# A change to a kernel

A Trainium2 kernel in Tile. Each change is traced through the code before it is run; then its result is given, and at the end why.

## The inputs

From the reference program:

~~~python
D_MODEL = 1024
BATCH = 1
SEQ = 1024
DEPTH = 2
CHUNK = 64
Q_BLOCK = 128
A_HEADS = 8
A_HEAD_DIM = 64
A_WIDTH = A_HEADS * A_HEAD_DIM
IDX_HEADS = 8
IDX_DIM = 64
TOPK_MAX = 256
B_WIDTH = 512
B_GROUPS = 8
SHORT_CONV = 3
C_WIDTH = 512
POOL_WINDOWS = (2, 4, 8, 16)
C_GROUPS = len(POOL_WINDOWS)
C_GROUP_DIM = C_WIDTH // C_GROUPS
D_HEADS = 8
D_NOPE = 64
D_ROPE = 32
D_V = 64
Q_LORA = 384
KV_LORA = 256
ROPE_BASE = 10000.0
D_FF = 2816
FFN_CONV = 3
LN_EPS = 1e-5
RMS_EPS = 1e-6
DN_ALPHA = (2 * DEPTH) ** 0.25
DN_BETA = (8 * DEPTH) ** -0.25
NEG = -1e30
EVEN_SIZES = (A_WIDTH, A_WIDTH, A_WIDTH, IDX_HEADS * IDX_DIM, IDX_DIM, IDX_HEADS,
              B_WIDTH, B_WIDTH, B_WIDTH)
EVEN_IN = sum(EVEN_SIZES)
EVEN_OUT = A_WIDTH + B_WIDTH
ODD_SIZES = (C_WIDTH, Q_LORA, KV_LORA, D_ROPE)
ODD_IN = sum(ODD_SIZES)
ODD_OUT = C_WIDTH + D_HEADS * D_V
N_EVEN = (DEPTH + 1) // 2
N_ODD = DEPTH // 2
kernel_name = "hybrid_streaming_dsa_shortconv_pool_mla"
~~~

The reference program's inputs, by name, type and shape:

~~~text
x: float32 [1, 1024, 1024]
c: float32 [1, 1024]
ada_w: float32 [2, 1024, 6144]
ada_b: float32 [2, 6144]
ln_mix_g: float32 [2, 1024]
ln_mix_b: float32 [2, 1024]
ln_ffn_g: float32 [2, 1024]
ln_ffn_b: float32 [2, 1024]
ev_w_in: float32 [1, 1024, 3656]
ev_conv_w: float32 [1, 3, 512]
ev_w_out: float32 [1, 1024, 1024]
od_w_in: float32 [1, 1024, 1184]
pool_w: float32 [1, 4, 128, 128]
pool_scale: float32 [1, 512]
q_norm_g: float32 [1, 384]
w_uq: float32 [1, 384, 768]
kv_norm_g: float32 [1, 256]
w_ukv: float32 [1, 256, 1024]
od_w_out: float32 [1, 1024, 1024]
ffn_w_up: float32 [2, 1024, 5632]
ffn_conv_w: float32 [2, 3, 5632]
ffn_w_down: float32 [2, 2816, 1024]
~~~

## The kernel

This version passes the check below. Parts that the changes do not touch are left out, as marked.

~~~python
import numpy as np
from contextlib import ExitStack
from copy import copy
from itertools import chain
import concourse.bass as bass
import concourse.tile as tile
from concourse import mybir
from concourse._compat import with_exitstack
F32 = mybir.dt.float32
F32R = mybir.dt.float32r
I32 = mybir.dt.int32
BF16 = mybir.dt.bfloat16
# ... lines 13 to 15 left out
PSUM = bass.MemoryType.PSUM
P = 128
D = 1024
S = 1024
KD = D // P
# ... lines 21 to 26 left out
LN_EPS = 1e-5
# ... lines 28 to 30 left out
LOWEST = -3e38
# ... lines 32 to 58 left out
def _chan(v):
    v = np.asarray(v)
    return np.ascontiguousarray(v.reshape(-1, P).T)
def layout(inp):
    a = {}
    inp = {k: np.asarray(v) for k, v in inp.items()}
    a["xT"] = np.ascontiguousarray(inp["x"][0].T).reshape(KD, P, S)
    a["cT"] = _chan(inp["c"][0])
    a["ada_w"] = np.ascontiguousarray(
        inp["ada_w"].reshape(DEPTH, D, 6, KD, P).transpose(0, 2, 3, 4, 1)
    )
    a["c_row"] = np.ascontiguousarray(np.broadcast_to(inp["c"], (P, D)))
    a["ada_0"] = np.ascontiguousarray(
        inp["ada_w"][0, :, : 2 * D].reshape(KD, P, 2, KD, P).transpose(3, 1, 0, 2, 4)
# ... lines 73 to 171 left out
    a["c_qs"] = np.ascontiguousarray(
        np.repeat((64 ** -0.5 / slopes).reshape(4, 2), 64, axis=1).T.astype(f)
# ... lines 174 to 187 left out
    a["c_mask"] = mk.reshape(32, 2 * S)
    return a
@with_exitstack
def trunk(ctx, tc, t, out):
    nc = tc.nc
    V, A, G, T = nc.vector, nc.scalar, nc.gpsimd, nc.tensor
    def pool(name, bufs=1, side="left", space=None):
        if space is not None:
            return tc.tile_pool(name=name, bufs=bufs, space=space, reuse_waits="tile")
        return tc.tile_pool(name=name, bufs=bufs, side=side, reuse_waits="tile")
    cpool = ctx.enter_context(pool("const"))
    wpool = ctx.enter_context(pool("w", bufs=3))
    mm = ctx.enter_context(pool("mm", bufs=4, space=PSUM))
    dram = ctx.enter_context(tc.tile_pool(name="dram", bufs=1, space=bass.MemoryType.DRAM))
    ctx.enter_context(tc.manual_schedule(engines={mybir.EngineType.PE}))
    clock = [0.0]
    later = []
    def spend(us):
        clock[0] += us
    def defer(delay, fn):
        later.append((clock[0] + delay, len(later), fn))
        later.sort(key=lambda e: e[0])
    def tick():
        while later and later[0][0] <= clock[0]:
            later.pop(0)[2]()
    def drain():
        while later:
            later.pop(0)[2]()
    def load(dst, src, eng=None):
        (eng or nc.sync).dma_start(dst, src)
    def const(name, shape, dt=F32, src=None):
        c = cpool.tile(shape, dt, name=name)
        load(c, t[src or name])
        return c
    def bank(name):
        return mm.tile([P, HALF], F32, tag="mm", name=name)
    aux = [None]
    def bank2(name):
        return aux[0].tile([P, S], F32, tag="s", name=name)
    def bank_aux(name):
        return aux[0].tile([P, HALF], F32, tag="aux", name=name)
    def half(hf):
        return slice(hf * HALF, (hf + 1) * HALF)
    def split(hi, lo, src, lo_eng="dve"):
        A.copy(hi, src)
        (V if lo_eng == "dve" else G).tensor_tensor(lo, src, hi.bitcast(F32), ALU.subtract)
    def fetch(src, name):
        raw = wpool.tile([P, 1024], F32, tag="raw", name=f"raw_{name}", bufs=2)
        load(raw[:, : src.shape[-1]], src)
        return raw
    def divide(raw, n, name, lo_eng="dve"):
        hi = wpool.tile([P, 1024], F32R, tag="whi", name=f"whi_{name}")
        lo = wpool.tile([P, 1024], F32R, tag="wlo", name=f"wlo_{name}")
        split(hi[:, :n], lo[:, :n], raw[:, :n], lo_eng=lo_eng)
        return hi[:, :n], lo[:, :n]
    def weights(src, name, lo_eng="dve"):
        raw = fetch(src, name)
        with tc.high_priority(offset=AHEAD):
            return divide(raw, src.shape[-1], name, lo_eng)
    def mm3(ps, w, x, start, stop, more=False):
        (wh, wl), (xh, xl) = w, x
        T.matmul(ps, lhsT=wh, rhs=xh, start=start, stop=False, skip_group_check=more)
        T.matmul(ps, lhsT=wh, rhs=xl, start=False, stop=False, skip_group_check=more)
        T.matmul(ps, lhsT=wl, rhs=xh, start=False, stop=stop, skip_group_check=more)
        spend(3 * max(ps.shape[-1], 60) / 2400.0)
    def project(ps, w, m, xs, stop=True):
        n = len(xs)
        for k in range(n):
            o = slice(k * m, (k + 1) * m)
            mm3(ps, (w[0][:, o], w[1][:, o]), xs[k], k == 0, stop and k == n - 1)
        tick()
    ident = const("ident", [P, P], src="c_id")
    ones = wpool.tile([P, 1024], F32, tag="raw", name="ones", bufs=2)[:, :2]
    V.memset(ones, 1.0)
    ones_r = cpool.tile([P, 2], F32R, name="ones_r")
    V.tensor_copy(ones_r, ones)
    cT = wpool.tile([P, 1024], F32, tag="raw", name="cT", bufs=2)[:, :KD]
    load(cT, t["cT"])
    ln = const("ln", [P, 8 * DEPTH * 4])
    cond = cpool.tile([P, KD], F32, name="cond")
# ... lines 268 to 273 stand in the diff
    def columns(hi, lo, n):
        ps = bank("cs")
        for j in range(n):
            for x in (hi, lo):
                T.matmul(
                    ps[:, 2 * j : 2 * j + 2],
                    lhsT=x[:, j * P : (j + 1) * P],
                    rhs=ones_r,
                    start=x is hi,
                    stop=x is lo,
                )
        spend(0.06 * n)
        return ps[:, : 2 * n].rearrange("p (a b) -> p a b", b=2)[:, :, 0]
    def bias_of(l, p):
        b = p.tile([P, 6, KD], F32, name=f"ada_b{l}", bufs=1)
        load(b, t["ada_b"][:, l * 48 : l * 48 + 48].rearrange("p (a b) -> p a b", b=KD))
        return b
    def set_mod(l, part, c, ps, bias):
        m_ = mod[l][:, part, c]
        V.tensor_tensor(m_, ps, bias[:, part, c], ALU.add)
        if part % 3:
            V.tensor_scalar(m_, m_, 1.0, None, ALU.add)
    class Modulation:
        def __init__(self, tp, bp, l, parts, n, bufs, cond=None, raws=()):
            self.bp, self.bias = bp, bias_of(l, bp)
            self.tp, self.l, self.n, self.bufs, self.raws = tp, l, n, bufs, raws
            self.todo = [(part, j) for part in parts for j in range(KD)]
            if cond is None:
                self.cond = tp.tile([P, D], F32, tag="cond", name=f"cond_row{l}", bufs=1)
                load(self.cond, t["c_row"])
                A.activation(self.cond, self.cond, AF.Silu)
            else:
                self.cond = cond
                load(raws[0], t["c_row"])
                A.activation(self.cond, raws[0], AF.Silu)
            self.done = 0
        def step(self):
            if self.done == len(self.todo):
                return
            part, j = self.todo[self.done]
            l, n = self.l, self.n
            if j == 0:
                self.acc = self.bp.tile([P, KD, D // n], F32, tag="mod_acc", name="mod_acc", bufs=2)
            for e in range(D // n):
                o = slice(e * n, (e + 1) * n)
                if self.raws:
                    raw = self.raws[(self.done + 1) % len(self.raws)]
                else:
                    raw = self.tp.tile([P, n], F32, tag="mod_raw", name="mod_raw", bufs=self.bufs)
                load(raw, t["ada_w"][l, part, j][:, o])
                V.tensor_tensor_reduce(
                    out=raw, in0=raw, in1=self.cond[:, o], scale=1.0, scalar=0.0,
                    op0=ALU.mult, op1=ALU.add, accum_out=self.acc[:, j, e : e + 1],
                )
            self.done += 1
            if j == KD - 1:
                a = self.acc
                for e in range(1, D // n):
                    V.tensor_tensor(a[:, :, 0], a[:, :, 0], a[:, :, e], ALU.add)
                set_mod(l, part, slice(0, KD), a[:, :, 0], self.bias)
    def lnp(which, l):
        o = (which * DEPTH + l) * 8
        return ln[:, o : o + 8]
    def affine(name, l, mix, ml, mp):
        g, b = (lnp(0, l), lnp(1, l)) if mix else (lnp(2, l), lnp(3, l))
        f = cpool.tile([P, 4, KD], F32, tag="affine", name=name, bufs=2)
        V.tensor_scalar(f[:, 0], g, ALPHA, None, ALU.mult)
        V.tensor_scalar(f[:, 1], b, ALPHA, None, ALU.mult)
        V.tensor_tensor(f[:, 2], g, mod[ml][:, mp + 1], ALU.mult)
        V.tensor_tensor(f[:, 3], b, mod[ml][:, mp + 1], ALU.mult)
        V.tensor_tensor(f[:, 3], f[:, 3], mod[ml][:, mp], ALU.add)
        return f
    xa_dram = dram.tile([2, KD, P, HALF], F32, name="xa_dram")
    class Stream:
        def __init__(self, name, norm=True):
            self.s = ExitStack()
            hp = self.s.enter_context(pool(f"h_{name}", side="right"))
            self.t = [hp.tile([P, 2, KD, HALF], F32R, name=f"h_{name}_{i}") for i in range(2)]
            self.name, self.n = name, ExitStack()
            if norm:
                self.r = self.n.enter_context(pool(f"r_{name}", bufs=10, side="right"))
                self.open_norm("0")
        def open_norm(self, e):
# ... lines 357 to 362 stand in the diff
            self.order = ["u0", "rawg", "cond", "u0", "mod_raw", "rawg", "u1", "u1"]
        def row(self, tag, name, dt=F32):
            if tag == "mod_raw":
                return [self.rows.tile([P, HALF], dt, tag=tag, name=name, bufs=2) for _ in "01"]
            w = S + 2 if tag[0] == "u" else S
            x = self.rows.tile([P, w], dt, tag=tag, name=name, bufs=1 if tag == "cond" else 2)
            return [x[:, half(e)] for e in range(2)]
        def spare(self, name, dt=F32):
            if not self.left[dt]:
                self.left[dt] = self.row(self.order[0], name, dt)
                self.order.append(self.order.pop(0))
            return self.left[dt].pop(0)
        def xs(self, hf):
            return [(self.t[hf][:, 0, k], self.t[hf][:, 1, k]) for k in range(KD)]
        def close_norm(self):
            self.n.close()
        def close(self):
            self.n.close()
            self.s.close()
    SQUARES = [(f"sq{e}", "ln_sq", 1) for e in range(2)] + [
        (tag, "ln_sq") for tag in ("sq", "sq", "xo", "xo", "h32", "h32")
    ]
    class Norm:
        def __init__(self, st, hf, gate, first=False, r=None, acc=None):
            self.st, self.hf, self.gate, self.first = st, hf, gate, first
            self.r = r or [None] * KD
            self.c, self.end = slice(0, HALF), False
            self.acc = self.tile("acc", "ln_acc") if acc is None else acc
        def part(self, c):
            nm = copy(self)
            nm.c = c
            nm.r = [x[:, c] for x in self.r]
            nm.acc = nm.tile("acc", "ln_acc")
            return nm
        def tile(self, tag, name, bufs=None):
            n = self.c.stop - self.c.start
            return self.st.tmp.tile([P, HALF], F32, tag=tag, name=name, bufs=bufs)[:, :n]
        def residual(self, dt, ps):
            xa = self.st.tmp.tile([P, HALF], F32, tag="xa", name="xa")
            if self.first:
                load(xa, t["xT"][dt, :, half(self.hf)])
                G.tensor_scalar(xa, xa, ALPHA, 0.0, ALU.mult, ALU.add)
            else:
                load(xa, xa_dram[self.hf, dt])
            self.r[dt] = self.st.r.tile([P, HALF], F32, tag="r", name="r")
            self.gated(dt, ps, xa)
        def more(self, dt, ps):
            self.gated(dt, ps, self.r[dt])
        def gated(self, dt, ps, x):
            with tc.high_priority(offset=AHEAD):
                V.scalar_tensor_tensor(
                    self.r[dt], ps, self.gate[:, dt : dt + 1], x, ALU.mult, ALU.add
                )
        def add(self, n, order=range(KD)):
            r = self.r[order[n]]
            if n:
                eng = V if self.end and n >= KD - 1 else G
                with tc.high_priority(offset=AHEAD):
                    eng.tensor_tensor(self.acc, self.r[order[0]] if n == 1 else self.acc, r, ALU.add)
        def finish(self, f, h, dst=None, keep=False, delays=(3.0, 9.0)):
            self.f, self.h, self.dst, self.keep, self.delays = f, h, dst, keep, delays
            defer(delays[0], self.mean)
        def mean(self):
            r = self.r
            mean = bank_aux("ln_mean")[:, : self.c.stop - self.c.start]
            T.matmul(mean, lhsT=self.st.ones, rhs=self.acc, start=True, stop=True)
            spend(0.85)
            if self.end:
                self.sq = []
                with tc.high_priority(offset=AHEAD):
                    for dt in range(KD):
                        V.tensor_tensor(r[dt], r[dt], mean, ALU.subtract)
                        self.sq.append(self.tile(*SQUARES[dt]))
                        A.activation(self.sq[dt], r[dt], AF.Square)
                self.var()
                return
            acc = [self.tile(f"sq{e}", "ln_sq", 1) for e in range(2)]
            with tc.high_priority(offset=2 * AHEAD):
                for dt in range(KD):
                    V.tensor_tensor(r[dt], r[dt], mean, ALU.subtract)
                    e = dt % 2
                    if dt < 2:
                        A.activation(acc[e], r[dt], AF.Square)
                    else:
                        sq = self.tile("sq", "sq")
                        A.activation(sq, r[dt], AF.Square)
                        (G if e else V).tensor_tensor(acc[e], acc[e], sq, ALU.add)
            self.sq = acc
# ... lines 451 to 470 stand in the diff
                        xo, r[dt], f[:, 0, dt : dt + 1], f[:, 1, dt : dt + 1], ALU.mult, ALU.add
                    )
                else:
                    A.activation(
                        xo, r[dt], AF.Identity, bias=f[:, 1, dt : dt + 1],
                        scale=f[:, 0, dt : dt + 1],
                    )
                if self.h is None:
                    load(self.dst[dt, :, half(hf)][:, self.c], xo)
                    continue
                load(xa_dram[hf, dt], xo)
                h32 = r[dt] if self.keep else self.tile("h32", "h32")
                G.tensor_scalar(
                    h32, r[dt], f[:, 2, dt : dt + 1], f[:, 3, dt : dt + 1], ALU.mult, ALU.add
                )
                split(self.h.t[hf][:, 0, dt], self.h.t[hf][:, 1, dt], h32)
    class Early:
        def __init__(self, wsrc, k0, gate, first, ysplit, pool):
            self.pool = pool
            self.wsrc, self.k0, self.gate, self.first, self.ysplit = wsrc, k0, gate, first, ysplit
            self.steps = [(0, dt) for dt in range(KD)]
            self.loaded, self.ready = [], []
        def fetch(self):
            if not self.steps:
                return
            hf, dt = self.steps.pop(0)
            raw = self.pool.tile([P, 1024], F32, tag="raw", name=f"raw_{self.wsrc}_e", bufs=2)
            load(raw[:, :HALF], t[self.wsrc][dt][:, self.k0 * P : (self.k0 + 4) * P])
            load(raw[:, HALF:], t["xT"][dt, :, half(hf)] if self.first else xa_dram[hf, dt])
            self.loaded.append((hf, dt, raw))
        def prepare(self):
            if not self.loaded:
                return
            hf, dt, raw = self.loaded.pop(0)
            hi = wpool.tile([P, 1024], F32R, tag="whi", name=f"whi_{self.wsrc}_e")
            lo = wpool.tile([P, 1024], F32R, tag="wlo", name=f"wlo_{self.wsrc}_e")
            split(hi[:, :HALF], lo[:, :HALF], raw[:, :HALF])
            if self.first:
                G.tensor_scalar(raw[:, HALF:], raw[:, HALF:], ALPHA, 0.0, ALU.mult, ALU.add)
            self.ready.append((hf, dt, raw, hi, lo))
        def product(self):
            if self.ready:
                hf, dt, raw, hi, lo = self.ready[0]
                self.ps = bank("early")
                project(self.ps, (hi, lo), P, self.xs)
        def store(self):
            if self.ready:
                hf, dt, raw, hi, lo = self.ready.pop(0)
                xa, ps = raw[:, HALF:], self.ps
                V.scalar_tensor_tensor(xa, ps, self.gate[:, dt : dt + 1], xa, ALU.mult, ALU.add)
                load(xa_dram[hf, dt], xa)
        def stages(self):
            self.fetch()
            yield
            yield
            while self.loaded or self.ready:
                if self.loaded[0][1] == 0:
                    self.xs = []
                    yield from self.ysplit(self.loaded[0][0], self.xs)
                self.prepare()
                self.fetch()
                yield
                yield
                self.product()
                yield
                self.store()
                yield
    def out_proj(st, wsrc, k0, ysplit, gate, f, first):
        for hf in range(2):
            ks = range(8) if hf else range(k0, k0 + 4)
            xs = ysplit(hf, ks)
            nm = Norm(st, hf, gate, first and hf)
            held = []
            for dt in range(KD):
                src = t[wsrc][dt][:, ks[0] * P : (ks[-1] + 1) * P]
                w = weights(src, f"{wsrc}_{hf}_{dt}", lo_eng="pool" if hf else "dve")
                ps = bank("oproj")
                if hf == 0 and dt < 2:
                    project(ps, w, P, xs[:-1], stop=False)
                    held.append((dt, ps, w))
# ... lines 551 to 555 left out
                for e, ps, w in held:
                    if w is not None:
                        o = slice((len(xs) - 1) * P, len(xs) * P)
# ... lines 559 to 563 left out
    class Ffn:
# ... lines 565 to 586 left out
        def activate(self, pr, hf, us):
            y = []
            for n, (c, u) in enumerate(zip((pr, NPAIR + pr), us)):
                y.append(self.cv.tile([P, HALF], F32, tag=f"cv{n}", name="cv"))
                A.activation(y[n], u[:, 0:HALF], AF.Copy, scale=self.taps[:, c, 0:1])
                for k in (1, 2):
                    V.scalar_tensor_tensor(
                        y[n], u[:, k : k + HALF], self.taps[:, c, k : k + 1], y[n],
                        ALU.mult, ALU.add,
                    )
            A.activation(y[1], y[1], AF.Silu)
            V.tensor_tensor(y[0], y[0], y[1], ALU.mult)
# ... lines 599 to 638 left out
        def part(self, ps, w, xs, ks):
            for n, k in enumerate(ks):
                o = slice(k * P, (k + 1) * P)
# ... lines 642 to 646 left out
        def sums(self):
            st = self.st
            self.t1 = []
            for k in range(4):
# ... lines 651 to 653 left out
                G.tensor_tensor(b11, b[:, 0, k], b[:, 1, k], ALU.add)
                G.tensor_tensor(b21, b[:, 0, k + 4], b[:, 1, k + 4], ALU.add)
                t1 = st.tmp.tile([P, HALF], F32, tag=("xa", "acc")[k // 2], name="t1")
# ... lines 657 to 659 left out
                G.tensor_tensor(b21, b21, b22, ALU.subtract)
# ... lines 661 to 694 left out
        def prepare(self, n, name):
# ... lines 696 to 703 left out
            c0, c1 = slice(0, m), slice(m, 2 * m)
            with tc.high_priority(offset=AHEAD):
                s1, s2 = (tmp.tile([P, HALF], F32, tag="s", name="s", bufs=2)[:, :m] for _ in "12")
                G.tensor_tensor(s1, g[:, c0], g[:, c1], ALU.add)
                G.tensor_tensor(s2, s1, v[:, c0], ALU.subtract)
# ... lines 709 to 713 left out
                G.tensor_tensor(g[:, c0], v[:, c0], g[:, c0], ALU.subtract)
                G.tensor_tensor(v[:, c1], v[:, c1], s2, ALU.subtract)
# ... lines 716 to 720 left out
        def product(self, ps, w, b, start):
            n = len(b)
            for k in range(n):
                o = slice(k * P, (k + 1) * P)
# ... lines 725 to 729 left out
        def strassen(self):
# ... lines 731 to 734 left out
            first, second = slice(2, HALF + 2), slice(HALF + 2, S + 2)
# ... lines 736 to 820 left out
        def inputs(self, k, raw):
# ... lines 822 to 824 left out
            with tc.high_priority(offset=AHEAD):
                for n in range(4):
                    load(raw[n], self.z[len(REST) + k + n // 2 * 8, :, half(n % 2)])
                G.tensor_tensor(raw[1], raw[3], raw[1], ALU.subtract)
        def operands(self, k, which=slice(0, 7)):
            b11, t3, b21, b22 = self.raws[k]
            src = {"b11": b11, "b21": b21, "b22": b22, "t2": b11, "t1": b22, "t3": t3, "t4": b21}
            with tc.high_priority(offset=AHEAD):
                for e in SETS[which]:
                    x = self.at[k][e]
                    split(x[:, 0], x[:, 1], src[e], "pool" if e in POOLED[k] else "dve")
                    if e == "b11":
                        G.tensor_tensor(b11, t3, b11, ALU.add)
                    elif e == "b22":
                        G.tensor_tensor(b22, b22, b11, ALU.subtract)
                        G.tensor_tensor(b21, b21, b11, ALU.subtract)
# ... lines 841 to 844 left out
        def add(self, hf, dt, ps):
            r = self.res[hf][dt]
            with tc.high_priority(offset=2 * AHEAD):
                V.scalar_tensor_tensor(r, ps, self.gate[:, dt : dt + 1], r, ALU.mult, ALU.add)
        def down(self):
# ... lines 850 to 879 left out
            for n, (d, ks) in enumerate(UNITS):
# ... lines 881 to 884 left out
                if new:
                    self.operands(new, slice(0, 5))
# ... lines 887 to 902 left out
                if new:
                    self.operands(new, slice(5, 7))
# ... lines 905 to 923 left out
        def sum(self, n):
            if n == 0:
                acc = self.cv.tile([P, HALF], F32, tag="cv0", name="ln_acc")
                self.nm = Norm(self.st, 0, self.gate, r=self.res[0], acc=acc)
# ... lines 928 to 943 left out
        def left_weights(self, n, room):
            for i in range(4):
                with tc.high_priority(offset=AHEAD):
# ... lines 947 to 950 left out
                    c = slice(i % 2 * 2 * P, i % 2 * 2 * P + 2 * P)
# ... lines 952 to 956 left out
        def plain_product(self, ps, w, hf, dt, c=slice(0, HALF)):
# ... lines 958 to 963 left out
        def rest(self):
# ... lines 965 to 972 left out
            if last:
                parts = [nm.part(slice(o, o + 256)) for o in (0, 256)]
# ... lines 975 to 982 left out
    def ffn(l, st, gate, f, dst, between=None):
        Ffn(l, st, gate, f, dst, between)
    class Unit:
# ... lines 986 to 1005 left out
        def invert(self):
            self.rs = self.tmp.tile([P, 1], F32, tag="rs", name="rs", bufs=8)
            V.reciprocal(self.rs, self.ss)
        def normalise(self):
            pr = self.pr[:, : self.w]
            G.tensor_scalar(pr, pr, self.rs, 0.0, ALU.mult, ALU.add)
        def transpose(self):
            self.pt = []
            for c in range(0, self.i + 1, 4):
                m = min(4, self.i + 1 - c)
                pt = bank("pt")
                for j in range(m):
                    T.transpose(
                        pt[:, j * P : (j + 1) * P], self.pr[:, (c + j) * P : (c + j + 1) * P], ident
                    )
                spend(0.11 * m)
# ... lines 1022 to 1034 left out
        def values(self):
# ... lines 1036 to 1042 left out
            for j in range(self.i + 1):
                e = slice(1 if j == self.i else 0, 2)
# ... lines 1045 to 1047 left out
                T.matmul(
# ... lines 1049 to 1051 left out
                T.matmul(
# ... lines 1053 to 1055 left out
                spend(2 * ps.shape[-1] / 2400.0)
# ... lines 1057 to 1088 left out
    def scores(ps, i, qhl, khl, rows):
        qc = slice(i * P, (i + 1) * P)
# ... lines 1091 to 1100 left out
    def stack(dst, src, c, scale=None):
        for n in range(2):
            own, rest = slice(64 * n, 64 * n + 64), slice(64 - 64 * n, 128 - 64 * n)
            A.copy(dst[n][own, c], src[own])
            V.tensor_tensor(dst[n][rest, c], src[own], dst[n][own, c].bitcast(F32), ALU.subtract)
    def rows_of(n):
        n = n % 2
        return slice(64 * n, 64 * n + 64), slice(64 - 64 * n, 128 - 64 * n)
    def scores2(ps, i, q, kh, kl):
        qc = slice(i * P, (i + 1) * P)
        w = (i + 1) * P
        for c in range(0, w, HALF):
            e = min(c + HALF, w)
            T.matmul(ps[:, c:e], lhsT=q[:, qc], rhs=kh[:, c:e], start=True, stop=False)
            T.matmul(ps[:, c:e], lhsT=q[:, qc], rhs=kl[:, c:e], start=False, stop=True)
            spend(2 * max(e - c, 256) / 2400.0)
# ... lines 1117 to 1131 left out
    tmp = ipx.enter_context(pool("idxtmp", bufs=2, side="right"))
# ... lines 1133 to 1140 left out
    def start_load(k):
# ... lines 1142 to 1146 left out
        acc = tmp0.tile([P, 2 * P], F32, tag="acc0", name="acc0", bufs=2)
        V.tensor_scalar(acc, raw[:, 0], cond[:, 0:1], None, ALU.mult)
        for j in range(1, KD):
            V.scalar_tensor_tensor(acc, raw[:, j], cond[:, j : j + 1], acc, ALU.mult, ALU.add)
        hi = tmp0.tile([P, 2 * P], F32R, tag="hi0", name="hi0", bufs=2)
        lo = tmp0.tile([P, 2 * P], F32R, tag="lo0", name="lo0", bufs=2)
        split(hi, lo, acc)
        return x, hi, lo
    def start_mod(k, x, hi, lo):
        ps = columns(hi, lo, 2)
        for part in range(2):
            set_mod(0, part, slice(k, k + 1), ps[:, part : part + 1], bias0)
        A.activation(x, x, AF.Identity, bias=mod[0][:, 0, k : k + 1], scale=mod[0][:, 1, k : k + 1])
# ... lines 1160 to 1168 left out
    def start_products(k):
        for n, m, ps in first:
            for hf in range(len(ps) if isinstance(ps, list) else 2):
                d = ps[hf] if isinstance(ps, list) else ps[:m, half(hf)]
                o = slice(k * m, (k + 1) * m)
# ... lines 1174 to 1213 left out
    def more_queries(m, w=None):
        halves = range(2) if w is None else range(1, 2)
        w = w or weights(t["w_ev"][m], f"qi{m}")
        for hf in halves:
            ps = bank("qi")
            for k, x in enumerate(h.xs(hf)):
                o = slice(k * P, (k + 1) * P)
# ... lines 1221 to 1228 left out
    for i in range(8):
        T.transpose(ps[:, 8 * i : 8 * i + 8], wiT[64:72, i * P : (i + 1) * P], ident[64:72, 64:72])
# ... lines 1231 to 1234 left out
        return tmp.tile([P, S], F32, tag=tag, name=tag)
    class Projections:
# ... lines 1237 to 1244 left out
        def steps(self):
# ... lines 1246 to 1253 left out
            for n, (nm, m) in enumerate(kinds):
                for hf in range(2):
                    ps = bank(nm)
                    for k, x in enumerate(h.xs(hf)):
                        o = slice(k * P, (k + 1) * P)
# ... lines 1259 to 1272 left out
        def leave(self, nm, m, hf, ps):
            c = half(hf)
            if nm == "q":
                A.activation(q32[:, m, c], ps, AF.Copy, scale=qs[:, m : m + 1])
# ... lines 1277 to 1286 left out
            elif nm == "xb":
# ... lines 1288 to 1291 left out
                V.tensor_tensor(u[:, 2 + hf * HALF : 2 + (hf + 1) * HALF], ps, self.conv["cg"][:, c], ALU.mult)
                if hf:
                    self.taps(m)
            else:
                V.tensor_tensor(yb[:, m, c], ps, yb[:, m, c], ALU.mult)
        def rows(self, m, hf, vt):
            ps = bank("vT")
            for j in range(4):
                T.transpose(ps[:, j * P : (j + 1) * P], vt[:, j * P : (j + 1) * P], ident)
            spend(0.45)
            dst = v32[:, hf * 4 : hf * 4 + 4, m * P : (m + 1) * P]
            self.after(0, lambda: A.copy(dst, ps.rearrange("p (a b) -> p a b", b=P)))
        def taps(self, m):
            u, y = self.conv["u"], yb[:, m]
            A.mul(y, u[:, 0:S], ctap[:, m, 0:1])
            for k in (1, 2):
                V.scalar_tensor_tensor(
                    y, u[:, k : k + S], ctap[:, m, k : k + 1], y, ALU.mult, ALU.add
# ... lines 1310 to 1312 left out
    mods = Modulation(modp, modp, 0, range(2, 4), D, 3)
    def index(heads, others, rate):
        n = 0.0
        for i in range(7, 1, -1):
            w_ = (i + 1) * P
            for hd in heads:
# ... lines 1319 to 1325 left out
                if hd == 0:
                    V.tensor_scalar(dd[i], rl[:, :w_], wc, None, ALU.mult)
                else:
                    V.scalar_tensor_tensor(dd[i], rl[:, :w_], wc, dd[i], ALU.mult, ALU.add)
# ... lines 1330 to 1361 left out
    tmp = prj.enter_context(pool("prj", bufs=1, side="right"))
# ... lines 1363 to 1368 left out
    mods = Modulation(None, tk, 0, range(4, 6), D, 0, cond_row, (eq, pre))
    def count(cnt, d, w, thr, op):
        V.tensor_scalar(junk[0][:, :w], d, thr, 0.0, op, ALU.add, accum_out=cnt)
    class Rows:
# ... lines 1373 to 1387 left out
        def setup(self):
# ... lines 1389 to 1392 left out
            V.tensor_scalar(self.sig, self.pos, 2.0, -1.0, ALU.mult, ALU.add)
            V.tensor_tensor(self.kk, self.pos, lim[:, 6:12], ALU.mult)
            V.tensor_tensor(self.kk, self.kk, lim[:, 0:6], ALU.add)
            for j, d, w in self.blk:
                V.tensor_scalar(d, d, self.col(self.sig, j), None, ALU.mult)
                self.exclude(j)
                a, b = (-2.0, float(w + 1)) if j in ON_ACT else (-1.0, float(w))
                V.tensor_scalar(self.col(self.limit, j), self.col(self.kk, j), a, b, ALU.mult, ALU.add)
# ... lines 1401 to 1403 left out
        def signs(self):
            for j in ON_ACT:
                _, d, w = self.blk[j]
                A.activation(
                    junk[1][:, :w], d, AF.Sign, bias=self.col(self.cand.bitcast(F32), j),
                    scale=-1.0, accum_out=self.col(self.cnt, j),
# ... lines 1410 to 1418 left out
        def step_up(self):
            V.tensor_copy(self.cand.bitcast(F32), self.tau.bitcast(F32))
            for j in ON_ACT:
# ... lines 1422 to 1427 left out
                V.tensor_scalar(eq[:, :w], d, c, 2 * BIG, ALU.is_le, ALU.mult)
# ... lines 1429 to 1431 left out
        def result(self):
            V.tensor_tensor(self.xt, self.cand.bitcast(F32), self.sig, ALU.mult)
            for j, d, w in self.blk:
                V.tensor_scalar(d, d, self.col(self.sig, j), None, ALU.mult)
                self.exclude(j)
                count(self.col(self.cnt, j), d, w, self.col(self.xt, j), ALU.is_gt)
            V.tensor_scalar(self.need, self.cnt, -1.0, float(TOPK), ALU.mult, ALU.add)
        def mask(self):
            for j, d, w in self.blk:
# ... lines 1441 to 1443 left out
                V.scalar_tensor_tensor(
                    eq[:, :w], pre[:, :w], self.col(self.need, j), eq[:, :w], ALU.is_le, ALU.mult
                )
                V.scalar_tensor_tensor(d, d, x1, eq[:, :w], ALU.is_le, ALU.subtract)
                V.scalar_tensor_tensor(d, d, -BIG, dtab[:, S - w :], ALU.mult, ALU.add)
# ... lines 1449 to 1454 left out
    with tc.manual_schedule(engines={E.DVE}):
# ... lines 1456 to 1472 left out
        doubled(0, slice(0, S), V)
        stacked(0, slice(0, S), V)
# ... lines 1475 to 1486 left out
    with ExitStack() as s:
        pp = s.enter_context(pool("pair", bufs=2, side="right"))
        tmp = s.enter_context(pool("att", bufs=3, side="right"))
# ... lines 1490 to 1494 left out
        def prepare(hd):
            heads_[hd] = [pp.tile([P, S], F32R, tag=tag, name=tag) for tag in ("q", "kh", "kl")]
            for fn in (doubled, stacked):
                for hf in range(2):
                    fn(hd, half(hf), G)
                    yield
        def prepare_v(m):
            v = vs[m] = pp.tile([P, 8, 2, P], F32R, tag="v", name="v")
            for hf in range(2):
                r = slice(4 * hf, 4 * hf + 4)
# ... lines 1505 to 1507 left out
        def unit(m, i, n, first):
            w = (i + 1) * P
            slope = 2.0 ** -(2 * m + n + 1)
            rows = slice(64 * n, 64 * n + 64)
            def peak(ps, pr, mx):
                V.tensor_tensor_reduce(
                    out=pr, in0=ps, in1=dd[i] if i >= 2 else dtab[:, S - w :],
                    scale=-slope, scalar=-LOWEST, op0=ALU.add, op1=ALU.min, accum_out=mx,
                )
            def weigh(ps, pr, mx, ss):
                A.activation(pr, pr, AF.Exp, bias=mx, scale=-1.0, accum_out=ss)
# ... lines 1519 to 1592 left out
    def rotate(dst, ps, a0, rtab0, c, tmp, tag1, tag2):
        t1 = tmp.tile([P, HALF], F32, tag=tag1, name="rot1", bufs=2)
        t2 = tmp.tile([P, HALF], F32, tag=tag2, name="rot2", bufs=1) if tag2 else h.spare("rot2")
        V.tensor_tensor(t1[64:96], ps[a0 : a0 + 32], rope[rtab0 : rtab0 + 32, c], ALU.mult)
        V.tensor_tensor(
            t2[64:96], ps[a0 + 32 : a0 + 64], rope[rtab0 + 32 : rtab0 + 64, c], ALU.mult
        )
        V.tensor_tensor(dst, t1[64:96], t2[64:96], ALU.add)
    with ExitStack() as s:
        tmp = s.enter_context(pool("odprj", bufs=1))
        edge = tmp.tile([P, 4, 16], F32, name="edge")
        V.memset(edge, 0.0)
        def latents(hf, z, acc, n, mi, lo):
            ps = bank("ms")
            T.matmul(ps, lhsT=ones_lat[:, mi], rhs=acc, start=True, stop=True)
            spend(0.85)
            rstd = h.spare("zrstd")
            A.activation(rstd, ps, AF.Sqrt, bias=eps_rms)
            V.reciprocal(rstd, rstd)
            for m in range(n):
                V.scalar_tensor_tensor(
                    z[m], z[m], latg[:, lo + m : lo + m + 1], rstd, ALU.mult, ALU.mult
# ... lines 1615 to 1629 left out
        for hf in range(2):
            c = half(hf)
            xs = h.xs(hf)
            for base, n, mi, lo in ((4, 3, 0, 0), (7, 2, 1, 3)):
                z = []
                acc = tmp.tile([P, HALF], F32, tag="zacc", name="zacc", bufs=2)
# ... lines 1636 to 1641 left out
                if not (hf or mi):
                    for k in PAIRED:
                        o = slice(k * P, (k + 1) * P)
# ... lines 1645 to 1650 left out
                for m in range(n):
                    ps = blocks[m][0]
                    z.append(h.spare("z"))
                    with tc.high_priority(offset=AHEAD):
                        A.copy(z[m], ps)
                        if m == 0:
                            A.activation(acc, ps, AF.Square)
                        else:
                            sq = h.spare("zsq")
                            A.activation(sq, ps, AF.Square)
                            V.tensor_tensor(acc, acc, sq, ALU.add)
                defer(
                    9.0 if mi == 0 else 6.0, lambda hf=hf, z=z, acc=acc, n=n, mi=mi, lo=lo: latents(hf, z, acc, n, mi, lo)
# ... lines 1664 to 1666 left out
            for m in (3, 0, 1, 2) if hf else range(4):
# ... lines 1668 to 1684 left out
                if hf == 0:
                    V.tensor_tensor(s_[:, 16:32], s_[:, 16:32], icnt[:, m], ALU.mult)
# ... lines 1687 to 1690 left out
                V.scalar_tensor_tensor(
                    pd[:, o:], s_[:, 16 + o :], 1.0 / win, u[:, 16 + o :], ALU.mult, ALU.subtract
# ... lines 1693 to 1701 left out
    with ExitStack() as s:
        vp = s.enter_context(pool("mlav", side="right"))
        pp = s.enter_context(pool("mlap", bufs=2, side="right"))
        tmp = s.enter_context(pool("mlat", bufs=2, side="right"))
# ... lines 1706 to 1713 left out
        for n, tiles in enumerate((qtile, ktile)):
# ... lines 1715 to 1761 left out
        def prepare_v(hd):
            v = vv_[hd] = pp.tile([P, 8, P], F32R, tag="v", name="v")
            for o in (0, 4):
                r = slice(o, o + 4)
# ... lines 1766 to 1770 left out
        def unit(hd, i, first):
            m, n = hd // 2, hd % 2
            def sc(ps):
                scores(ps, i, qq_[hd], kk_[hd], slice(0, P))
            def peak(ps, pr, mx):
                V.tensor_reduce(mx, ps, AX.X, ALU.max, negate=True)
            def weigh(ps, pr, mx, ss):
                A.activation(pr, ps, AF.Exp, bias=mx, accum_out=ss)
# ... lines 1779 to 1789 left out
        for j in range(8):
            ps = bank("uv")
            o = slice(j * P, (j + 1) * P)
# ... lines 1793 to 1839 left out
    last = cpool.tile([P, 4, KD], F32, tag="affine", name="last", bufs=2)
# ... lines 1841 to 1854 left out
def kernel(**inputs):
# ... lines 1856 to 1863 left out
    y = r.results[0]["out_xT"].reshape(D, S)
    return np.ascontiguousarray(y.T)[None]
~~~

## The check

Each version is built for the chip and then run in the instruction-level simulator with its race detector on. The run must end, and the outputs must be finite and agree with the reference within bounds. A version can fail by a data race, a semaphore race, a deadlock, NaN or inf, wrong values, a read of memory that it has not written, or a refusal by the build. The simulator fills memory that was never written with NaN and refuses most reads of bytes that still belong to an earlier tile. Tile gives a tile its slot at its first write; tiles of one tag take their slots in the order in which the code first writes them, while other ready work may be reordered; a deadlock over slots is found when the kernel is built.

## Change 1, to the kernel above

~~~diff
--- before.py
+++ after.py
@@ -268,6 +268,8 @@
     A.activation(cond, cT, AF.Silu)
     eps_ln = cpool.tile([P, 1], F32, name="eps_ln")
     V.memset(eps_ln, LN_EPS)
+    eps_row = cpool.tile([P, 1], F32, name="eps_row")
+    V.memset(eps_row, LN_EPS * 4 / D)
     eps_rms = cpool.tile([P, 1], F32, name="eps_rms")
     V.memset(eps_rms, RMS_EPS)
     mod = [cpool.tile([P, 6, KD], F32, name=f"mod{l}") for l in range(DEPTH)]
@@ -357,6 +359,10 @@
             self.tmp = self.n.enter_context(pool(f"ln{e}_{self.name}", bufs=2, side="right"))
             self.ones = self.tmp.tile([P, P], F32, tag="ones", name="ones_d", bufs=1)
             V.memset(self.ones, 1.0 / D)
+            self.spread = self.tmp.tile([P, 2, P], F32, tag="spread", name="spread", bufs=1)
+            for g in range(2):
+                for r_ in range(2):
+                    V.memset(self.spread[64 * r_ : 64 * r_ + 64, g], 1.0 / D if g == r_ else 0.0)
         def open_rows(self):
             self.rows = self.n.enter_context(pool(f"rows_{self.name}", side="right"))
             self.left = {F32: [], F32R: []}
@@ -451,20 +457,32 @@
             defer(self.delays[1], self.var)
         def var(self):
             r, f, hf = self.r, self.f, self.hf
-            var = bank_aux("ln_var")[:, : self.c.stop - self.c.start]
+            q = (self.c.stop - self.c.start) // 2
+            var = bank_aux("ln_var")[:, :q]
             n = len(self.sq)
-            for e in range(n):
-                T.matmul(var, lhsT=self.st.ones, rhs=self.sq[e], start=e == 0, stop=e == n - 1)
+            for g in range(2):
+                for e in range(n):
+                    T.matmul(
+                        var[64 * g : 64 * g + 64], lhsT=self.st.ones[:, :64],
+                        rhs=self.sq[e][:, g * q : g * q + q], start=e == 0, stop=e == n - 1,
+                    )
             spend(1.7)
-            rstd = self.tile("acc", "rstd")
+            rs = self.tile("acc", "rstd")[:, :q]
             with tc.high_priority(offset=2 * AHEAD):
-                A.activation(rstd, var, AF.Sqrt, bias=eps_ln)
-                V.reciprocal(rstd, rstd)
+                A.activation(rs, var, AF.Sqrt, bias=eps_row, scale=4.0 / D)
+                V.reciprocal(rs, rs)
+            rstd = bank_aux("rstd")[:, : 2 * q]
+            for g in range(2):
+                T.matmul(
+                    rstd[:, g * q : g * q + q], lhsT=self.st.spread[:, g], rhs=rs, start=True,
+                    stop=True,
+                )
+            spend(1.2)
             pooled = ()
             if rstd.shape[-1] < HALF:
                 pooled = (3, 5) if self.end else PAIRED
             for dt in PAIRED:
-                (G if dt in pooled else V).tensor_tensor(r[dt], r[dt], rstd, ALU.mult)
+                V.tensor_tensor(r[dt], r[dt], rstd, ALU.mult)
                 xo = r[dt] if self.h is None else self.tile("xo", "xo")
                 if self.end and dt in (3, 5, 6, 7):
                     (G if dt in pooled else V).tensor_scalar(
~~~

### Trace

1. The diff, hunk by hunk.
- Hunk 1 adds `eps_row`, [128, 1] fp32 in `cpool`, set to `LN_EPS * 4 / D`.
- Hunk 2 adds `self.spread`, [128, 2, 128] fp32, tag "spread", bufs=1, in the `ln` pool, written by four memsets on partition halves.
- Hunk 3a narrows `var` (PSUM, tag "aux") to q columns and splits the variance into two groups on partitions 0-63 and 64-127.
- Hunk 3b renames the SBUF tile of tag "acc" to `rs`, width q, and gives Sqrt `bias=eps_row, scale=4.0 / D`.
- Hunk 3c adds a second "aux" PSUM tile `rstd`, written by two matmuls with `spread[:, g]`.
- Hunk 3d puts the multiply by `rstd` always on VectorE.

2. Sizes. `xT` is reshaped to (KD, P, S), `bank2` is [P, S], and `range(2)` halves cover S = 1024, so HALF = 512. A full Norm has `self.c = slice(0, HALF)` and q = 256. The parts in `rest` are `slice(o, o + 256)`, so q = 128.

3. Is `spread` written in full before it is read? The loop writes (g=0, rows 0-63) = 1/D, (g=0, rows 64-127) = 0, (g=1, rows 0-63) = 0, (g=1, rows 64-127) = 1/D. All 128 × 2 × 128 elements are covered, in `open_norm`, beside the memset of `self.ones` that `mean` already needs. The partition starts are 0 and 64, and a memset has no SBUF input. `eps_row` is set at the top, before any Norm exists. Both names are defined at first use.

4. The variance matmuls. `lhsT=self.st.ones[:, :64]` is K = 128, M = 64; `rhs` is [128, q]; the output is [64, q]. With g = 0 the output is partitions 0-63 and the columns are 0..q-1 of `sq[e]`; with g = 1 it is partitions 64-127 and columns q..2q-1. The Trainium skill, "TensorE: Matmul & The Clock Gate", states that the output's start partition is the column tile and may be 0, 32, 64 or 96. A start of 64 is on that list. Both operands start at partition 0, so both groups use one row tile.

5. Does the second `start=True` damage the first group in the shared bank? The Trainium skill, "PSUM — Partial Sum Buffer", states that a first matmul clears written-bits, not data, over the bank on the quadrants it writes, and that matmuls complete in program order. For n = 2: g=0 e=0 starts on quadrants 0-1, e=1 adds and stops; g=1 e=0 starts on quadrants 2-3, e=1 adds and stops. For `self.end`, n = 8 and the pattern is the same. Group 0 is closed before group 1 opens, and their quadrants differ. After the loop `var[p, j]` is the variance of token j for p < 64 and of token q + j for p ≥ 64, since `ones` holds 1/D and the squares sum over all 1024 channels.

6. The Sqrt. The activation computes func(scale · in + bias): sqrt(var · 4/D + LN_EPS · 4/D) = sqrt(4/1024) · sqrt(var + eps) = sqrt(var + eps) / 16. The reciprocal gives `rs` = 16 / sqrt(var + eps). It reads `var[:, :q]` on all 128 partitions, which step 5 wrote in full, and writes `rs[:, :q]`. The argument is at least 1e-5/256 ≈ 3.9e-8, positive, so the result is finite.

7. Does the spread matmul cancel the factor 16? `rstd[m, g*q + j]` = Σ_k `spread[k, g, m]` · `rs[k, j]`. For g = 0 only rows 0-63 carry weight: 64 · (1/1024) · 16 / sqrt(var_j + eps) = 1 / sqrt(var_j + eps). 64/1024 = 1/16, and 1/16 · 16 = 1 exactly in powers of two. For g = 1 rows 64-127 give token q + j in column q + j. The zero-weight rows multiply finite values from step 6, so they add 0 and no NaN. Every output partition m holds the same row, which is what the old `rstd` held, in the same token order.

8. The two `rstd` matmuls share one bank and all four quadrants. Each has `start=True, stop=True` and its own columns: 0..255 and 256..511 for a full Norm, 0..127 and 128..255 for a part. The second start clears the bits of the first result but leaves the data, and nothing accumulates onto it later. VectorE reads columns 0..2q-1, all written. Output width q ≤ 256 fits a bank. Both operands are fp32 in SBUF, the form `mean` uses with `self.st.ones` and `self.acc`.

9. Legality of the multiply. `V.tensor_tensor(r[dt], r[dt], rstd, ALU.mult)` has one PSUM input and one SBUF input, within the limit of one PSUM tensor input. GpSimd cannot read PSUM, and hunk 3d removed the `G` branch from exactly this line. The remaining `(G if dt in pooled else V).tensor_scalar(xo, r[dt], f...)` and the `h32` line touch SBUF alone. `rstd.shape[-1]` is 2q, 512 or 256, equal to the old width, so `pooled` is chosen as before and the shape matches `r[dt]`.

10. Can the extra "aux" tile deadlock over slots? The line that opens the `aux[0]` pool is left out, so its slot count is not known. The worst case is one slot. The write order in one Norm is `ln_mean`, `ln_var`, `rstd`. `ln_mean` is released after the eight subtracts, which also feed the squares. `ln_var` is released after the Sqrt. The first `rstd` matmul needs `rs`, which already follows the Sqrt, so the slot is free when it is wanted. `rstd` is released after the eight multiplies, which need only `r[dt]` and `rstd`. No "aux" tile is allocated between the write of `rstd` and its last reader in the code: `spend` only advances the clock and `var` calls no `tick`. A later tile waits on instructions that come earlier in the code, so the printed lines form no cycle.

11. TensorE neighbours and the "acc" tag. TensorE is under `manual_schedule`, so the `rstd` matmuls stand directly behind the variance matmuls and wait for Sqrt and reciprocal, which depend on those matmuls and on an "acc" slot. That slot is requested at the same point as the old `rstd` tile. Its earlier holder, `ln_acc` read by the mean matmul, precedes it in code. `rs` is now released after two matmuls instead of eight multiplies, so the tag is held for less time. With two parts: `ln_acc` of each part fills the two slots, and `rs` of the first takes the slot its own mean matmul freed. The waits between TensorE, ScalarE and VectorE on `var`, `rs` and `rstd` are tile dependencies; no semaphore is written by hand and no wait is removed.

12. Space. `spread` adds 2 · 128 · 4 = 1024 bytes per partition to each open `ln` pool, and `eps_row` adds one small padded tile. Most pool allocations are left out, so the total cannot be formed. The kernel reuses tags heavily (`SQUARES`, `spare`), which suggests small headroom. PSUM gains no tag: `rstd` is the same [P, HALF] "aux" shape.

13. Weighing. The arithmetic reproduces the old `rstd`, every new read has a writer, and the engine rule for PSUM is kept. The riskiest new access is the pair of accumulation groups in one `var` bank, closed by `var[64 * g : 64 * g + 64]` with `start=e == 0`, which puts them on separate quadrants one after the other. The open risk is a refusal for SBUF space from the added kilobyte, which the printed lines neither show nor exclude. The forecast is a pass.

Verdict before the run: it passes the check (chance of passing: 66 in 100).

### Result

The version passed the check. It also gave the right result on a Trainium2 chip.

## Why change 1 passed

A near version failed with a data race:

~~~text
PsumBankConflict: PSUM bank conflict (core 0): PE WRITE(rstd_5677) and the earlier PE WRITE(rstd_5677) both use PSUM bank 4, partitions 0-31, and nothing orders them: the earlier instruction is PE instruction #2694 and engine PE is only synchronized with PE instructions through #2693. PSUM collision: two Tensor Engine matmuls from different row tiles (stationary operands at SBUF partitions 0 and 64, tiling mode 64x128) write the same PSUM bank quadrant (partitions 0-127 and 0-127) without ordering. The PE array runs different row tiles of one tiling mode concurrently; on trn2 this is NRT error 1004 (PSUM_COLLISION) at 4 or more fp32 columns per matmul and silently wrong sums at 1-2 columns.
[cut]
~~~

From that version to this one:

~~~diff
--- before.py
+++ after.py
@@ -360,4 +360,8 @@
             self.ones = self.tmp.tile([P, P], F32, tag="ones", name="ones_d", bufs=1)
             V.memset(self.ones, 1.0 / D)
+            self.spread = self.tmp.tile([P, 2, P], F32, tag="spread", name="spread", bufs=1)
+            for g in range(2):
+                for r_ in range(2):
+                    V.memset(self.spread[64 * r_ : 64 * r_ + 64, g], 1.0 / D if g == r_ else 0.0)
         def open_rows(self):
             self.rows = self.n.enter_context(pool(f"rows_{self.name}", side="right"))
@@ -470,7 +474,6 @@
             rstd = bank_aux("rstd")[:, : 2 * q]
             for g in range(2):
-                r_ = slice(64 * g, 64 * g + 64)
                 T.matmul(
-                    rstd[:, g * q : g * q + q], lhsT=self.st.ones[r_], rhs=rs[r_], start=True,
+                    rstd[:, g * q : g * q + q], lhsT=self.st.spread[:, g], rhs=rs, start=True,
                     stop=True,
                 )
~~~

The weakest place is the pair of matmuls that write `rstd`: both land in one PSUM bank on all 128 partitions. The deciding rule comes from the Trainium skill, "PSUM — Partial Sum Buffer": matmuls from different row tiles must not access one bank at once, and disjoint columns do not help. The row tile follows from where the operands start in SBUF.

The near version used `lhsT=self.st.ones[r_], rhs=rs[r_]` with `r_ = slice(64 * g, 64 * g + 64)`. The stationary operands started at partitions 0 and 64, which the message names: two 64x128 row tiles writing `rstd_5677` in bank 4, PE #2694 unordered against the later write. Message and skill agree on error 1004 at 4 or more columns; these matmuls write 256 or 128.

The output slice `rstd[:, g * q : g * q + q]` is the same in both versions. Here `lhsT=self.st.spread[:, g], rhs=rs` protects it: both matmuls contract over all 128 partitions from partition 0, so there is one row tile. The zero halves from the `spread` memsets select the rows instead, and 64 · (1/1024) · 16 = 1 keeps the value. The chip run also gave the right result.

The trace in hindsight. Steps 7 and 8 decided the forecast: step 7 summed over all 128 rows of `spread`, with 64/1024 · 16 = 1, and step 8 checked the shared `rstd` bank for written-bits and coverage. Step 8 never asked the row-tile question for that bank; step 4 asked it for `var` alone. Step 13 therefore ranked the `var` bank riskiest, while the near version failed on `rstd`. Step 2 inferred HALF = 512 from shapes, step 10 rested on the left-out `aux[0]` pool line, and step 12 guessed at small headroom. The pass settles both open doubts: the added 1024 bytes per pool fit, and the build found no slot deadlock.

To carry over. When a change makes two matmuls write the same PSUM bank and quadrant, check the start partitions of their SBUF operands as well as the start flags: without ordering, different row tiles of one tiling mode collide even on disjoint columns. A full 128-row stationary operand with zeroed halves, as `spread[:, g]`, keeps both in one row tile.
